# A change to a kernel

A Trainium2 kernel in raw Bass. Each change is traced through the code before it is run; then its result is given, and at the end why.

## The inputs

From the reference program:

~~~python
D_MODEL = 1024
BATCH = 1
SEQ = 512
DEPTH = 1
HEAD_DIM = 64
A_GROUPS = ((128, 1), (512, 4), (2048, 16))
A_HEADS = 4
B_Q_HEADS = 8
B_KV_HEADS = 2
B_GROUP = B_Q_HEADS // B_KV_HEADS
B_WINDOW = 128
C_HEADS = 4
X_HEADS = 4
MEM_LEN = 256
D_FF = -(-8 * D_MODEL // (3 * 256)) * 256
NUM_BUCKETS = 32
MAX_DISTANCE = 2048
BLOCK = 128
N_A_BIAS = len(A_GROUPS) * A_HEADS
N_BIAS_HEADS = N_A_BIAS + B_Q_HEADS
FGATE_BIAS = 3.0
NEG_INF = -1e30
LN_EPS = 1e-5
ALPHA = (2 * DEPTH) ** 0.25
BETA = (8 * DEPTH) ** -0.25
IN_SPLITS = (
    len(A_GROUPS) * A_HEADS * HEAD_DIM,
    len(A_GROUPS) * A_HEADS * HEAD_DIM,
    len(A_GROUPS) * A_HEADS * HEAD_DIM,
    B_Q_HEADS * HEAD_DIM,
    B_KV_HEADS * HEAD_DIM,
    B_KV_HEADS * HEAD_DIM,
    C_HEADS * HEAD_DIM,
    C_HEADS * HEAD_DIM,
    C_HEADS * HEAD_DIM,
    C_HEADS,
    3 * D_MODEL,
)
IN_WIDTH = sum(IN_SPLITS)
SPLIT_POINTS = [int(p) for p in np.cumsum(IN_SPLITS)[:-1]]
~~~

The reference program's inputs, by name, type and shape:

~~~text
x: float32 [1, 512, 1024]
mem: float32 [1, 256, 1024]
w_in: float32 [1, 1024, 6916]
b_in: float32 [1, 6916]
attn_sinks: float32 [1, 8]
w_branch_a: float32 [1, 256, 1024]
w_branch_b: float32 [1, 512, 1024]
w_branch_c: float32 [1, 256, 1024]
w_mix_out: float32 [1, 1024, 1024]
ln1_g: float32 [1, 1024]
ln1_b: float32 [1, 1024]
w_xq: float32 [1, 1024, 256]
w_xkv: float32 [1, 1024, 512]
w_xo: float32 [1, 256, 1024]
ln2_g: float32 [1, 1024]
ln2_b: float32 [1, 1024]
w_ffn_in: float32 [1, 1024, 5632]
w_ffn_out: float32 [1, 2816, 1024]
ln3_g: float32 [1, 1024]
ln3_b: float32 [1, 1024]
rel_bias: float32 [32, 20]
~~~

## The kernel

This version passes the check below. Parts that the changes do not touch are left out, as marked.

~~~python
from contextlib import ExitStack
import numpy as np
import concourse.bass as bass
from concourse import mybir
from concourse.alu_op_type import AluOpType as ALU
F32 = mybir.dt.float32
F32R = mybir.dt.float32r
BF16 = mybir.dt.bfloat16
ACT = mybir.ActivationFunctionType
P = 128
D = 1024
SEQ = 512
MEM = 256
DH = 64
KT = D // P
TT = SEQ // P
N_AH, N_G = 4, 3
N_BH, N_BKV, N_CH, N_XH = 8, 2, 4, 4
D_FF = 2816
# ... lines 20 to 29 left out
GATES = 3844
# ... lines 31 to 75 left out
PF = 79
PO = PF + 2 * (D_FF // P)
P_END = PO + D_FF // P
N_PAIR = D // 256
FF_T = D_FF // P
FF_PAIR = FF_T // 2
FRONT = ([("piece", 18), ("scores", 0), ("piece", 19), ("scores", 1), ("piece", 20), ("scores", 2), ("piece", 21),
          ("scores", 3), ("piece", 22), ("piece", 23), ("piece", 24), ("forward", 0), ("piece", 25), ("piece", 26),
          ("piece", 27), ("back", 0), ("piece", 28), ("piece", 29), ("turns", 0), ("piece", 30)])
# ... lines 85 to 91 stand in the diff
N_TAIL = 6
def products_in_order():
    order = []
    for n in range(N_BLOCK):
# ... lines 96 to 101 left out
        order += [("P6", n), ("P2", n), ("P7", n)]
    return order + [("P4", N_BLOCK - 1), ("P3", N_BLOCK - 1)]
PRODUCT = {key: m for m, key in enumerate(products_in_order())}
LAST = N_BLOCK - 1
def counted(p):
    return p if p < PO else p - 2 * N_BLOCK
# ... lines 108 to 124 left out
def make_jobs():
    jobs = []
    for h in range(N_AH):
        base, pair, part = 2048 * h, h - h % 2, h % 2
        even, odd = head_units(pair), head_units(pair + 1)
# ... lines 130 to 132 left out
        for at, kind, b0, first in ((1, "A1", 896, True), (3, "A2", 1408, False)):
# ... lines 134 to 147 left out
        pair, at = h - h % 2, [2048 * h + a for a in C_AT]
# ... lines 149 to 187 left out
def build_layer(nc, A, out):
# ... lines 189 to 238 left out
    w_f1 = A["w_ffn_in"][0].rearrange("(k p) n -> p k n", p=P)
# ... lines 240 to 243 left out
    with ExitStack() as ctx:
        def sem(name):
            return ctx.enter_context(nc.semaphore(name))
        def sb(name, shape, dt=F32, stack=None):
            return (stack or ctx).enter_context(nc.sbuf_tensor(name, shape, dt))
        sb("pad_base", [P, 96])
        raw = [sb(f"raw{i}", [P, 2048]) for i in range(2)]
        w_hi = [sb(f"w_hi{i}", [P, 1024], F32R) for i in range(2)]
        w_lo = [sb(f"w_lo{i}", [P, 1024], F32R) for i in range(2)]
        xt_hi = sb("xt_hi", [P, KT, SEQ], F32R)
        xt_lo = sb("xt_lo", [P, KT, SEQ], F32R)
# ... lines 255 to 297 left out
        sa = sb("sa", [P, 2, 512])
        ht = sb("ht", [P, 512])
# ... lines 300 to 334 left out
        with ExitStack() as keep:
# ... lines 336 to 345 left out
            with ExitStack() as st:
# ... lines 347 to 349 left out
                with ExitStack() as st2:
                    o_hi = sb("o_hi", [P, KT, SEQ], F32R, st2)
                    sb("pad_v", [P, PAD_V], F32, st2)
                    o_lo = sb("o_lo", [P, KT, SEQ], F32R, st2)
                    m_hi = sb("m_hi", [P, KT, SEQ], F32R, st2)
                    m_lo = sb("m_lo", [P, KT, SEQ], F32R, st2)
                with ExitStack() as st2:
                    x_hi = sb("x_hi", [P, 4, 1024], F32R, st2)
                    sb("pad_x", [P, PAD_V], F32, st2)
                    x_lo = sb("x_lo", [P, 4, 1024], F32R, st2)
# ... lines 360 to 364 left out
                xr = sb("xr", [P, SEQ], F32, st)
                xm = sb("xm", [P, SEQ], F32, st)
                sb("pad_c", [P, 2 * KT * SEQ + PAD_V - N_XH // 2 * MEM - 2 * N_XH * DH - 6 * 1024 - 3 * SEQ], F32, st)
                qx = sb("qx", [P, 2, SEQ], F32, st)
                probx = sb("probx", [P, 2, 2048], F32, st)
                ptx = sb("ptx", [P, PT_SLOTS, 512], F32, st)
                ox_hi = sb("ox_hi", [P, 2, SEQ], F32R, st)
                ox_lo = sb("ox_lo", [P, 2, SEQ], F32R, st)
# ... lines 373 to 380 stand in the diff
        raw_in = [sem(f"raw_in{i}") for i in range(2)]
        first_in = sem("first_in")
        first_hi, first_lo = sem("first_hi"), sem("first_lo")
        hi_done, lo_done, piece_done = sem("hi_done"), sem("lo_done"), sem("piece_done")
# ... lines 385 to 388 left out
        turned, turn_hi, turn_lo = sem("turned"), sem("turn_hi"), sem("turn_lo")
# ... lines 390 to 408 left out
        merge_step, ffn_step = sem("merge_step"), sem("ffn_step")
# ... lines 410 to 412 left out
            sem("rows_done"), sem("y_done"), sem("mean_done"), sem("sq_done"), sem("rstd_done"), sem("norm_done"), sem("gb_in"))
        memkv_out, xq_ps, xq_out, zero_ready = sem("memkv_out"), sem("xq_ps"), sem("xq_out"), sem("zero_ready")
# ... lines 415 to 423 stand in the diff
            sem("seed_done"), sem("u2_done"), sem("u3_done"), sem("c22_done"), sem("c12_done"))
        silu0_done, silu1_done = sem("silu0_done"), sem("silu1_done")
        m0_done, m1_done, hh_done = sem("m0_done"), sem("m1_done"), sem("hh_done")
# ... lines 427 to 471 left out
        def split_slot(p):
# ... lines 473 to 477 left out
            if PF + 2 <= p < PF + 4:
                return c_hi[:, PF + 3 - p, :], c_lo[:, PF + 3 - p, :]
            if p == PO:
                return s1_hi[:, :], s1_lo[:, :]
            if PO + FF_T - N_TAIL <= p < PO + FF_T - 2:
                i = 2 * (p - (PO + FF_T - N_TAIL))
                return (x[:, i:i + 2, :].rearrange("p k c -> p (k c)") for x in (xt_hi, xt_lo))
            return w_hi[p % 2][:, :], w_lo[p % 2][:, :]
        def quarter(x):
            return x[:, :].rearrange("p (k c) -> p k c", k=4)
        def x_sum(j, part):
            if j == 4:
                return (xt_hi, xt_lo)[part][:, 0:4, 256:512]
            return quarter(((s1_hi, s1_lo), (s2_hi, s2_lo), (s3_hi, s3_lo))[j - 1][part])
        def left_operand(kind, part):
            x = (xt_hi, xt_lo)[part]
            if kind == "P1":
                return x[:, 0:4, 0:256]
            if kind == "P2":
                return x[:, 4:8, 0:256]
# ... lines 498 to 504 stand in the diff
        def right_operand(kind, n):
            if kind == "P1":
                return w_quarter(n, 0, 0)
            if kind == "P2":
# ... lines 509 to 511 left out
            if kind == "P5":
                return w_t1[:, :, :]
            if kind == "P7":
# ... lines 515 to 521 stand in the diff
        def bank_b(n):
            return ps[:, 5 + 2 * (n % 2), 0:256]
        def bank_c(n):
            return ps[:, 2 + n % 2, 256:512]
        def held(n):
            return u_a if n % 2 == 0 else ht
        LO, HI = slice(0, 256), slice(256, 512)
        def slot_spent(p):
# ... lines 530 to 541 left out
            if PF <= p < PF + 2:
                return p - 3
            if PF + 2 <= p < PF + 4:
# ... lines 545 to 550 left out
        def raw_piece(p):
            hi, lo = split_slot(p)
            i, slot = piece_place(p)
# ... lines 554 to 573 left out
        def chunk_loads(c):
# ... lines 575 to 582 left out
            if p < PVBC:
                n0 = 256 * (c - 3)
# ... lines 585 to 590 left out
            if c < 13:
                n0 = QB + 256 * (c - 11)
# ... lines 593 to 595 left out
            if c < 16:
                n0 = QC + 256 * (c - 14)
# ... lines 598 to 608 left out
        CG, CM, CF, CO = 16, 32, 40, 40 + 2 * FF_PAIR
# ... lines 610 to 616 left out
        F_IN = [arrive_at[CF - 2], arrive_at[CF - 1]]
        block = ctx.enter_context(nc.Block())
        @block.sync
        def _(sp):
            first_chunk = raw[0][:, :].rearrange("p (k c) -> p k c", k=KT)
            for n, (t, hf) in enumerate(X_TURNS):
                if t < 2:
                    cols = slice(512 * hf, 512 * hf + 512)
                    sp.dma_start(x_nat[:, t, cols], A["x"][0, t * P:(t + 1) * P, cols]).then_inc(x_in[t, hf], 16)
                elif hf == 0:
                    sp.dma_start(x_nat[:, t, :], A["x"][0, t * P:(t + 1) * P, :]).then_inc(x_in[t, hf], 16)
                if n == 0:
                    sp.dma_start(first_chunk[:, 0:4, :], chunk_loads(0)[0][1][:, 0:4, :]).then_inc(first_in, 16)
            sp.dma_start(first_chunk[:, 4:8, :], chunk_loads(0)[0][1][:, 4:8, :]).then_inc(raw_in[0], 16)
            def load(c):
                if c >= 2:
                    sp.wait_ge(lo_done, last_piece(c - 2) + 1)
                for dst, src in chunk_loads(c):
                    sp.dma_start(dst, src).then_inc(raw_in[c % 2], 16)
            load(1)
            for i in range(3):
                rows = slice(N_BUCKETS * i, N_BUCKETS * i + N_BUCKETS)
                sp.dma_start(one_hot[rows, :], A["one_hot"]).then_inc(table_src, 16)
                sp.dma_start(rel[rows, :], A["rel_bias"]).then_inc(table_src, 16)
            for dst, src in ((b_rows[0:30, :], A["b_in"][0:1, 0:30 * P].rearrange("a (n p) -> (a n) p", p=P)),
# ... lines 642 to 647 left out
                sp.dma_start(dst, src).then_inc(small_in, 16)
            def tables(tab, rows, h0, nh, width, cols):
                for a in range(0, P, ROW_COPIES):
                    src = bass.AP(rows, h0 * ROW_COPIES * width + P - 1 - a,
                                  [[width - 1, ROW_COPIES], [ROW_COPIES * width, nh], [1, cols]])
                    sp.dma_start(tab[a:a + ROW_COPIES, h0:h0 + nh, :], src).then_inc(table_in, 16)
            for c in range(2, CG):
                load(c)
                if c == TAB_A_AFTER:
                    sp.wait_ge(seg_out, 16 * 4)
                    sp.wait_ge(mem_turned, 4)
# ... lines 659 to 663 left out
                if c == 3:
                    sp.dma_start(mem_nat[:, :, :], A["mem"][0].rearrange("(m p) n -> p m n", p=P)).then_inc(mem_in, 16)
            for i in range(N_PAIR):
                for q in range(4):
                    sp.wait_ge(lo_done, i * 8 + (PG + 2 * q - 2))
                    k8 = raw[q % 2][:, :].rearrange("p (k c) -> p k c", k=KT)
                    if q < 3:
                        n0 = GATES + q * D + i * 256
                        sp.dma_start(k8, w_in[:, :, n0:n0 + 256]).then_inc(raw_in[q % 2], 16)
                    else:
                        for w, (k0, k1) in zip(w_br, ((0, 2), (2, 6), (6, 8))):
                            sp.dma_start(k8[:, k0:k1, :], w[:, :, i * 256:(i + 1) * 256]).then_inc(raw_in[1], 16)
            for c in range(CM, CF):
                load(c)
                if c == CM:
                    sp.wait_ge(o_ab_lo, N_OUT_AB)
                    sp.wait_ge(o_lo_done, KT - N_OUT_AB)
                    sp.dma_start(resid[:, :, :], A["x"][0].rearrange("(t p) n -> p t n", p=P)).then_inc(resid_in, 16)
                    for i, w in enumerate(("ln1_g", "ln1_b")):
                        sp.dma_start(gb[:, i, :], A[w][0:1, :].to_broadcast([P, D])).then_inc(gb_in, 16)
# ... lines 684 to 701 stand in the diff
                if n < 2:
                    sp.wait_ge(op_lo, PRODUCT["P3", LAST - 1 + n] + 1)
                else:
                    sp.wait_ge(lo_done, counted(PO + 2 * n - 2))
                sp.dma_start(raw[n % 2][:, :].rearrange("p (k c) -> p k c", k=2),
                             w_f2[:, 2 * n:2 * n + 2, :]).then_inc(raw_in[n % 2], 16)
                if n == 1:
                    sp.wait_ge(prod_done, PRODUCT["P6", LAST] + 1)
                    for i, w in enumerate(("ln3_g", "ln3_b")):
                        sp.dma_start(gb[:, i, :], A[w][0:1, :].to_broadcast([P, D])).then_inc(gb_in, 16)
            for t in range(TT - 1):
                sp.wait_ge(norm_done, 2 * TT + t + 1)
                sp.dma_start(out[0, t * P:(t + 1) * P, :], resid[:, t, :]).then_inc(stored, 16)
            for c in range(2):
                sp.wait_ge(norm_done, 3 * TT + c)
                cols = slice(512 * c, 512 * c + 512)
                sp.dma_start(out[0, (TT - 1) * P:, cols], resid[:, TT - 1, cols]).then_inc(stored, 16)
            sp.wait_ge(stored, 16 * (TT + 1))
        @block.gpsimd
        def _(pool):
# ... lines 722 to 748 left out
            for i in range(2):
                pool.tensor_copy(rel_part[:, i, :], left).then_inc(pool_step, 1)
                pool.wait_ge(pool_step, steps + 2 + 2 * i)
                pool.tensor_tensor(rel_left[:, i, :], left, rel_part[:, i, :], ALU.subtract).then_inc(pool_step, 1)
# ... lines 753 to 784 left out
            for m in range(N_OUT_AB):
# ... lines 786 to 791 left out
                pool.tensor_tensor(o_lo[:, m, :], qk[:, OUT_TILES[m], :], o_hi[:, m, :].bitcast(F32),
                                   ALU.subtract).then_inc(o_ab_lo, 1)
            def widen_cross(pair):
                c = stat_col("X", 2 * pair, 0)
                pool.wait_ge(rsum_ready, N_OUT - N_AH + pair + 1)
                if pair:
                    pool.wait_ge(recip_ps, N_OUT - N_AH + 1)
# ... lines 799 to 818 stand in the diff
                t = n % TT
                if n == TT:
# ... lines 821 to 827 stand in the diff
                pool.tensor_tensor(rstd[:, t:t + 1], var[:, t:t + 1], half[:, 0:1], ALU.pow).then_inc(rstd_done, 1)
        @block.scalar
        def _(act):
            def split(p):
                c = chunk_of(p)
                act.wait_ge(raw_in[c % 2], arrive_at[c])
                if p == PO:
                    act.wait_ge(prod_done, PRODUCT["P5", LAST] + 1)
                elif PO < p < PO + 3 or PO + FF_T - N_TAIL <= p < PO + FF_T - 2:
                    act.wait_ge(prod_done, PRODUCT["P7", LAST] + 1 if p == PO + 1 else len(PRODUCT))
                elif p >= 2:
                    act.wait_ge(piece_done, counted(slot_spent(p)) if p < PO else counted(slot_spent(p) + 2) - 2)
                src, hi, _ = raw_piece(p)
                act.copy(hi, src).then_inc(hi_done, 1)
            def turn_drain(n, count):
                t, hf = n // 2, n % 2
                act.wait_ge(turned, count + 1)
                act.copy(xt_hi[:, 4 * hf:4 * hf + 4, t * P:(t + 1) * P],
                         ps[:, 2 * t + hf, :].rearrange("p (k c) -> p k c", k=4)).then_inc(turn_hi, 1)
            def first_split(q):
                act.wait_ge(first_in, 16)
                cols = slice(512 * q, 512 * q + 512)
                act.copy(w_hi[0][:, cols], raw[0][:, cols]).then_inc((first_hi, hi_done)[q], 1)
            def x_drain(n):
                t, hf = X_TURNS[n]
                act.wait_ge(turned, n + 1)
                act.copy(xt_hi[:, 4 * hf:4 * hf + 4, t * P:(t + 1) * P],
# ... lines 855 to 871 left out
            def pt_drain(n):
                if pt_count(n)[0] is pt_act:
# ... lines 874 to 878 left out
                    act.copy(turned_probs(n)[:, 0:w], ps[:, turn_bank(n), 0:w]).then_inc(pt_act, 1)
            def first_part(k):
                act.wait_ge(av_done, acc_end[2 * k] + 1)
                half_ = acc_half("A0", k)
                act.copy(qk[half_, k // 2, :], ps[half_, acc_bank(2 * k), :]).then_inc(acc_act, 1)
            def recip_copy(k):
                act.wait_ge(recip_ps, k - N_AH + 1)
                act.wait_ge(acc_dve, k - 1)
                act.copy(qk[:, T_RECIP + k % 2, :], ps[:, recip_bank(k), :]).then_inc(recip_out, 1)
            def cross_recip(pair):
# ... lines 889 to 891 left out
                act.copy(xr[:, :], ps[:, X_RECIP[pair], :]).then_inc(recip_out, 1)
            def cross_hi(u):
                cols = slice(256 * (u % 2), 256 * (u % 2) + 256)
                act.wait_ge(xm_done, u + 1)
                act.copy(ox_hi[:, u // 2, cols], xm[:, cols]).then_inc(ox_hi_done, 1)
# ... lines 897 to 956 left out
            def gate_iteration(i, last, first=False):
                for q in range(8):
# ... lines 959 to 964 left out
                    if q < 6:
                        br, b = q // 2, q % 2
                        act.wait_ge(piece_done, i * 8 + (p + 1))
                        act.activation(sg[:, q, :], ps[:, q, :], ACT.Sigmoid,
                                       bias=bias_t[:, bass.ds(i * 2 + (30 + 8 * br + b), 1)]).then_inc(sig_done, 1)
            def gate_split(i, q, wrap):
                p = PG + q
                c = q // 2
                slot = c % 2
                base = arrive_at[CG - 2 + slot]
                within = {0: 16, 1: 16, 2: 32, 3: 64}[c]
                act.wait_ge(raw_in[slot], (i + wrap) * G_ARR[slot] + (base + within))
                act.wait_ge(piece_done, (i + wrap) * 8 + (p - 1))
                v = raw[slot][:, :].rearrange("p (k c) -> p k c", k=KT)[:, :, (q % 2) * P:(q % 2 + 1) * P]
                act.copy(w_hi[p % 2][:, :].rearrange("p (k c) -> p k c", k=KT), v).then_inc(hi_done, 1)
# ... lines 980 to 1017 left out
            split(PF)
# ... lines 1019 to 1021 left out
            split(PF + 1)
# ... lines 1023 to 1031 left out
            split(PF + 2)
            split(PF + 3)
            square(TT + 2)
# ... lines 1035 to 1050 stand in the diff
                    return
                m = PRODUCT[kind, n]
# ... lines 1053 to 1084 stand in the diff
                act.activation(sa[:, 0, HI], bank_c(n), ACT.Silu).then_inc(silu0_done, 1)
            def silu_second(n):
# ... lines 1087 to 1102 stand in the diff
                    hold_u3(n - 1)
                    op_round("P3", n - 1)
# ... lines 1105 to 1132 stand in the diff
                    sum_round(4)
            split(PO)
            hold_u3(LAST)
# ... lines 1136 to 1138 left out
            round_second(LAST // 2)
# ... lines 1140 to 1144 left out
        def _(dve):
# ... lines 1146 to 1150 left out
            def f32(ap):
                return ap.bitcast(F32)
            def rest_of(p):
                dve.wait_ge(hi_done, counted(p) + 1)
                src, hi, lo = raw_piece(p)
                dve.tensor_tensor(lo, src, f32(hi), ALU.subtract).then_inc(lo_done, 1)
            def turn_drain(n, count):
# ... lines 1158 to 1160 left out
                dve.tensor_tensor(xt_lo[at], ps[:, 2 * t + hf, :].rearrange("p (k c) -> p k c", k=4),
                                  f32(xt_hi[at]), ALU.subtract).then_inc(turn_lo, 1)
            def first_rest(q):
                dve.wait_ge((first_hi, hi_done)[q], 1)
                cols = slice(512 * q, 512 * q + 512)
                dve.tensor_tensor(w_lo[0][:, cols], raw[0][:, cols], f32(w_hi[0][:, cols]),
                                  ALU.subtract).then_inc((first_lo, lo_done)[q], 1)
            def x_drain(n):
# ... lines 1169 to 1171 left out
                dve.tensor_tensor(xt_lo[at], ps[:, X_BANK[n], :].rearrange("p (k c) -> p k c", k=4),
                                  f32(xt_hi[at]), ALU.subtract).then_inc(turn_lo, 1)
# ... lines 1174 to 1181 left out
            def drain_piece(p):
                if p == PV0 + 1:
                    dve.wait_ge(piece_done, p + 1)
                    for b in range(2):
                        dve.tensor_tensor(va[:, 2 * b:2 * b + 2, 0:256], ps[:, b, :].rearrange("p (t c) -> p t c", t=2),
                                          bv[:, 0:256].unsqueeze(1).broadcast_to([P, 2, 256]), ALU.add).then_inc(proj_out, 1)
                elif p == PV12 + 3:
                    dve.wait_ge(piece_done, p + 1)
                    for t in range(TT):
                        dve.tensor_tensor(va[:, t, 256:768], ps[:, 2 + t, :], bv[:, 256:768], ALU.add).then_inc(proj_out, 1)
                elif PQA <= p < PVBC:
                    n = p - PQA
                    dve.wait_ge(piece_done, p + 1)
                    bank = (6, 7, 0, 1)[n % 4]
                    if n < 6:
# ... lines 1197 to 1200 left out
                        dve.tensor_scalar(dst, src, bias_t[:, n:n + 1], SCALE, ALU.add, ALU.mult).then_inc(proj_out, 1)
                    else:
# ... lines 1203 to 1205 left out
                        dve.tensor_scalar(dst, src, bias_t[:, n:n + 1], None, ALU.add).then_inc(proj_out, 1)
                elif p == PVBC + 3:
                    dve.wait_ge(piece_done, p + 1)
# ... lines 1209 to 1422 left out
            def gate_rest(i, q, wrap):
                p = PG + q
                slot = (q // 2) % 2
# ... lines 1426 to 1523 left out
            def memory_key_out(n):
                dve.wait_ge(piece_done, PKX + n + 1)
                dve.tensor_copy(kx[:, n, :], ps[:, n, 0:MEM]).then_inc(memkv_out, 1)
            def query_out(half_t, n):
                if half_t == 0:
                    dve.wait_ge(xq_ps, n + 1)
                else:
                    dve.wait_ge(piece_done, PXQ + n + 1)
# ... lines 1532 to 1569 left out
            dve.wait_ge(piece_done, PVX + 2)
# ... lines 1571 to 1576 left out
            rest_of(PF)
# ... lines 1578 to 1581 left out
            rest_of(PF + 1)
# ... lines 1583 to 1594 left out
            rest_of(PF + 2)
# ... lines 1596 to 1599 left out
            rest_of(PF + 3)
            norm_gamma(TT + 3)
# ... lines 1602 to 1617 stand in the diff
            def op_rest(kind, n):
                if n > LAST:
                    return
                m = PRODUCT[kind, n]
                dve.wait_ge(op_hi, m + 1)
# ... lines 1623 to 1629 stand in the diff
            def weight_t4(n):
                dve.wait_ge(op_lo, PRODUCT["P6", n] + 1)
                dve.tensor_tensor(w_t2[:, :, :], w_quarter(n, 1, 0), w_t2[:, :, :], ALU.subtract).then_inc(t4_done, 1)
            def add_c22(n):
                dve.wait_ge(u3_done, n + 1)
                dve.tensor_tensor(held(n)[:, HI], bank_b(n), held(n)[:, HI], ALU.add).then_inc(c22_done, 1)
            def add_c12(n):
                dve.wait_ge(prod_done, PRODUCT["P3", n] + 1)
                dve.wait_ge(u2_done, n + 1)
                dve.tensor_tensor(held(n)[:, LO], bank_b(n), held(n)[:, LO], ALU.add).then_inc(c12_done, 1)
            def times_left(j):
                dve.wait_ge(prod_done, PRODUCT["P2", 2 * j + 1] + 1)
                dve.wait_ge(silu0_done, 2 * j + 1)
                dve.tensor_tensor(sa[:, 0, LO], bank_a(1), sa[:, 0, LO], ALU.mult).then_inc(m0_done, 1)
            def times_right(j):
                dve.wait_ge(prod_done, PRODUCT["P4", 2 * j + 1] + 1)
                dve.wait_ge(silu0_done, 2 * j + 2)
                dve.tensor_tensor(sa[:, 0, HI], bank_c(1), sa[:, 0, HI], ALU.mult).then_inc(m0_done, 1)
            def times_second(j):
                dve.wait_ge(c22_done, 2 * j + 2)
                dve.wait_ge(c12_done, 2 * j + 2)
# ... lines 1651 to 1658 stand in the diff
                odd, j = n % 2, n // 2 - 1
                if n:
                    add_c22(n - 1)
                    op_rest("P3", n - 1)
                weight_t2(n)
# ... lines 1664 to 1673 stand in the diff
                op_rest("P1", n + 1)
                if not odd and n:
                    hidden_rest(j, 0)
                    times_second(j)
                op_rest("P4", n)
# ... lines 1679 to 1704 stand in the diff
            op_rest("P3", LAST)
            times_right(LAST // 2)
# ... lines 1707 to 1721 left out
        def _(pe):
            def mm3(dst, a_hi, a_lo, b_hi, b_lo, start, stop):
                pe.matmul(dst, a_hi, b_hi, start=start, stop=False)
                pe.matmul(dst, a_lo, b_hi, start=False, stop=False)
                return pe.matmul(dst, a_hi, b_lo, start=False, stop=stop)
            def tile_piece(p, bank, a_hi=xt_hi, a_lo=xt_lo, cols=slice(0, SEQ), at=0, signal=True, ks=range(KT)):
                wh, wl = (w.rearrange("p (k c) -> p k c", k=KT) for w in split_slot(p))
                n = cols.stop - cols.start
                for k in ks:
                    ins = mm3(ps[:, bank, at:at + n], wh[:, k, :], wl[:, k, :], a_hi[:, k, cols], a_lo[:, k, cols],
                              k == 0, k == KT - 1)
                if signal:
                    ins.then_inc(piece_done, 1)
# ... lines 1735 to 1739 left out
            def v_piece(p, k0, nk, cols, place, pick, x_hi=xt_hi, x_lo=xt_lo, tiles=TT):
                s = p % 2
                wh, wl = (w[s][:, 0:nk * cols].rearrange("p (k c) -> p k c", k=nk) for w in (w_hi, w_lo))
# ... lines 1743 to 1748 left out
                ins.then_inc(piece_done, 1)
# ... lines 1750 to 1756 left out
            def turn_x(n):
                t, hf = X_TURNS[n]
                pe.wait_ge(x_in[(t, hf) if t < 2 else (t, 0)], 16)
                if n >= 6:
                    pe.wait_ge(turn_lo, n - 6 + 1)
# ... lines 1762 to 1765 left out
            def values(p, t):
                pe.wait_ge(turn_lo, X_TURNS.index((t, p)) + 1)
# ... lines 1768 to 1778 left out
            for q in range(2):
                pe.wait_ge((first_hi, hi_done)[q], 1)
# ... lines 1781 to 2001 left out
            def gate_iteration(i, first=False):
# ... lines 2003 to 2015 left out
                for b in range(2):
# ... lines 2017 to 2023 left out
                    wh, wl = (w[p % 2][:, :].rearrange("p (k c) -> p k c", k=KT) for w in (w_hi, w_lo))
# ... lines 2025 to 2171 left out
            for q in range(2):
                pe.wait_ge(lo_done, PF + q + 1)
                pe.wait_ge(turn_lo, 4 * TT + q + 1)
# ... lines 2175 to 2178 left out
            pe.wait_ge(turn_lo, 4 * TT + 4)
            for q in range(2):
                by_part(q, xt_lo, range(KT), 0)
            for q in range(2, 4):
                pe.wait_ge(lo_done, PF + q + 1)
# ... lines 2184 to 2189 left out
            pe.wait_ge(turn_lo, 4 * TT + 8)
            by_part(0, xt_lo, range(KT), 256).then_inc(piece_done, 1)
            for q in range(1, 4):
                tile_piece(PF + q, q, cols=slice(256, 512), at=256)
            def product(kind, n):
                m = PRODUCT[kind, n]
                pe.wait_ge(op_lo, m + 1)
                if n == 0 and kind in ("P5", "P6", "P7", "P3"):
                    pe.wait_ge(sum_lo, {"P5": 1, "P6": 2, "P7": 3, "P3": 4}[kind])
# ... lines 2199 to 2207 left out
                elif kind == "P7":
# ... lines 2209 to 2215 left out
                dst = (bank_a if kind in ("P1", "P2") else bank_b if kind in ("P5", "P3") else bank_c)(n)
                clear = kind in ("P1", "P5")
                for k in range(4):
                    pe.matmul(dst, w_h[:, k, :], x_h[:, k, :], start=clear and k == 0, stop=False, skip_group_check=True)
# ... lines 2220 to 2225 stand in the diff
                    product("P4", n - 1)
                product("P5", n)
# ... lines 2228 to 2230 left out
                product("P2", n)
                product("P7", n)
            product("P4", LAST)
            product("P3", LAST)
            for k in range(FF_T - N_TAIL):
                pe.wait_ge(lo_done, counted(PO + k) + 1)
                pe.wait_ge(h_done, k + 1)
                for t in OUT_ORDER:
# ... lines 2239 to 2246 left out
                    for n in range(2):
                        ins = rows_part(PO + k, k, t, n, h_hi, h_lo, k == 0, False)
                ins.then_inc(piece_done, 1)
            for t in range(TT):
                rows_tail(PO, FF_T, N_TAIL, t, h_hi, h_lo, lambda k: pe.wait_ge(h_done, k + 1))
def v_piece_two(pe, p, w_hi, w_lo, x_hi, x_lo, ps, k0, tiles, place, mm3, pick, part=range(4)):
    wh, wl = (w[p % 2][:, :].rearrange("p (k c) -> p k c", k=4) for w in (w_hi, w_lo))
# ... lines 2254 to 2278 left out
~~~

## The check

Each version is built for the chip and then run in the instruction-level simulator with its race detector on. The run must end, and the outputs must be finite and agree with the reference within bounds. A version can fail by a data race, a semaphore race, a deadlock, NaN or inf, wrong values, a read of memory that it has not written, or a refusal by the build. The simulator fills memory that was never written with NaN and refuses most reads of bytes that still belong to an earlier tile. The race detector takes semaphore waits and drains, with what follows from them, as order. Queue order serves between TensorE's matmuls and transposes, except in the row-tile case below; on another engine it does not order a compute instruction's write after an earlier compute instruction's read, whatever the distance. It also counts as data races, when nothing orders them, two engines on one PSUM bank and 32-partition quadrant, reads included; two matmuls from different row tiles of one tiling mode into one bank and quadrant; and two Pool instructions in which different Q7 cores both read or both write the same 16 partitions, the cores being counted from each operand's start partition. A wait on an engine's compute instruction covers its earlier compute instructions. Most reads of SBUF or PSUM bytes last written under another tensor's name are refused, padding included.

## Change 1, to the kernel above

~~~diff
--- before.py
+++ after.py
@@ -85,7 +85,9 @@
 AMID_SCORES = 24
 GATE_AHEAD = 2
 OUT_ORDER = [0, 2, 1, 3]
-N_BLOCK = 2 * (D_FF // P // 2 - 1)
+N_WHOLE = 2
+H_WHOLE = 2 * N_WHOLE
+N_BLOCK = 2 * (D_FF // P // 2 - N_WHOLE)
 X_TURNS = [(0, 0), (1, 0), (0, 1), (1, 1), (2, 0), (2, 1), (3, 0), (3, 1)]
 X_BANK = (2, 3, 4, 5, 6, 7, 2, 3)
 BY_HALVES = (TT, TT + 1)
@@ -373,8 +375,8 @@
             with ExitStack() as st:
                 h_hi = sb("h_hi", [P, FF_T, SEQ], F32R, st)
                 with ExitStack() as st2:
-                    sb("hold_h", [P, 6 * SEQ], F32, st2)
-                    sums = sb("sums", [P, 8, 4, 256], F32, st2)
+                    sb("hold_h", [P, 8 * SEQ], F32, st2)
+                    sums = sb("sums", [P, 7, 4, 256], F32, st2)
                 h_lo = sb("h_lo", [P, FF_T, SEQ], F32R, st)
                 s3_hi = sb("s3_hi", [P, D], F32R, st)
         ps = ctx.enter_context(nc.psum_tensor("ps", [P, 8, 512], F32))
@@ -415,9 +417,7 @@
         xm_done, ox_hi_done, oxl_done = sem("xm_done"), sem("ox_hi_done"), sem("oxl_done")
         silu_done, h_done = sem("silu_done"), sem("h_done")
         half_in = [sem(f"half_in{i}") for i in range(2)]
-        left_sum, sum_done, sum3_done, sum_hi, sum_lo = (
-            sem("left_sum"), sem("sum_done"), sem("sum3_done"), sem("sum_hi"), sem("sum_lo"))
-        right_sum = sem("right_sum")
+        x_kept, x_whole, sum_done, sum_hi, sum_lo = sem("x_kept"), sem("x_whole"), sem("sum_done"), sem("sum_hi"), sem("sum_lo")
         t1_done, t2_done, t3_done, t4_done = sem("t1_done"), sem("t2_done"), sem("t3_done"), sem("t4_done")
         op_hi, op_lo, prod_done = sem("op_hi"), sem("op_lo"), sem("prod_done")
         seed_done, u2_done, u3_done, c22_done, c12_done = (
@@ -498,7 +498,7 @@
             if kind == "P4":
                 return x[:, 4:8, 256:512]
             return x_sum({"P5": 1, "P6": 2, "P7": 3, "P3": 4}[kind], part)
-        F11, F12, F21, F22, SUM1, SUM2, SUM3, SUM4 = (sums[:, i, :, :] for i in range(8))
+        F11, F12, F21, SUM1, SUM2, SUM3, SUM4 = (sums[:, i, :, :] for i in range(7))
         def w_quarter(n, row, col):
             k8 = raw[n % 2][:, :].rearrange("p (k c) -> p k c", k=KT)
             return k8[:, 4 * row:4 * row + 4, P * col:P * col + P]
@@ -515,7 +515,7 @@
                 return w_quarter(n, 0, 1)
             return w_t2[:, :, :]
         def op_slot(m, part):
-            w = (w_hi, w_lo)[part][m % 4 // 2]
+            w = (w_hi, w_lo)[part][(m + 2) % 4 // 2]
             return quarter(w[:, 512 * (m % 2):512 * (m % 2) + 512])
         def bank_a(n):
             return ps[:, 4 + 2 * (n % 2), 0:256]
@@ -684,18 +684,20 @@
             sp.wait_ge(norm_done, TT)
             for i, w in enumerate(("ln2_g", "ln2_b")):
                 sp.dma_start(gb[:, i, :], A[w][0:1, :].to_broadcast([P, D])).then_inc(gb_in, 16)
-            for q in range(2):
-                sp.wait_ge(lo_done, PF + 2 * q - 2)
-                sp.dma_start(raw[q][:, :].rearrange("p (k c) -> p k c", k=KT),
-                             w_f1[:, :, q * D_FF:q * D_FF + 256]).then_inc(raw_in[q], 16)
+            for i in range(N_WHOLE):
+                for q in range(2):
+                    sp.wait_ge(lo_done, i * 4 + (PF + 2 * q - 2))
+                    n0 = i * 256 + q * D_FF
+                    sp.dma_start(raw[q][:, :].rearrange("p (k c) -> p k c", k=KT),
+                                 w_f1[:, :, n0:n0 + 256]).then_inc(raw_in[q], 16)
             for n in range(N_BLOCK):
                 q = n % 2
                 if n < 2:
-                    sp.wait_ge(lo_done, PF + 2 * q + 2)
+                    sp.wait_ge(lo_done, 4 * N_WHOLE + PF + 2 * q - 2)
                 else:
                     sp.wait_ge(op_lo, PRODUCT["P3", n - 2] + 1)
                 k8 = raw[q][:, :].rearrange("p (k c) -> p k c", k=KT)
-                n0 = (1 + n // 2) * 256 + q * D_FF
+                n0 = (N_WHOLE + n // 2) * 256 + q * D_FF
                 sp.dma_start(k8[:, 0:4, :], w_f1[:, 0:4, n0:n0 + 256]).then_inc(half_in[q], 16)
                 sp.dma_start(k8[:, 4:8, :], w_f1[:, 4:8, n0:n0 + 256]).then_inc(raw_in[q], 16)
             for n in range(FF_PAIR):
@@ -799,20 +801,13 @@
                 by_head = rsum[:, c:c + 2 * TT].rearrange("p (h t) -> p t h", t=TT)
                 pool.tensor_copy(xw[:, :, :].rearrange("p t (h d) -> p t h d", h=2),
                                  by_head.unsqueeze(3).to_broadcast([P, TT, 2, DH])).then_inc(recip_wide, 1)
-            def left_sums():
-                pool.wait_ge(turn_lo, 4 * TT + 4)
-                pool.tensor_tensor(F11, xt_hi[:, 0:4, LO].bitcast(F32), xt_lo[:, 0:4, LO].bitcast(F32), ALU.add).then_inc(left_sum, 1)
-                pool.tensor_tensor(F12, xt_hi[:, 4:8, LO].bitcast(F32), xt_lo[:, 4:8, LO].bitcast(F32), ALU.add).then_inc(left_sum, 1)
-                pool.wait_ge(left_sum, 1)
-                pool.wait_ge(right_sum, 1)
-                pool.tensor_tensor(SUM3, F11, F21, ALU.subtract).then_inc(sum3_done, 1)
             def weight_sums(n):
                 pool.wait_ge(half_in[n % 2], 16 * (1 + n // 2))
                 if n:
                     pool.wait_ge(t2_done, n)
                     pool.wait_ge(op_lo, PRODUCT["P5", n - 1] + 1)
                 pool.tensor_tensor(w_t1[:, :, :], w_quarter(n, 0, 1), w_quarter(n, 0, 0), ALU.subtract).then_inc(t1_done, 1)
-                pool.wait_ge(raw_in[n % 2], F_IN[n % 2] + 16 * (2 + n // 2))
+                pool.wait_ge(raw_in[n % 2], F_IN[n % 2] + 16 * (N_WHOLE + 1 + n // 2))
                 pool.wait_ge(t1_done, n + 1)
                 pool.tensor_tensor(w_quarter(n, 0, 1), w_quarter(n, 1, 1), w_quarter(n, 0, 1), ALU.subtract).then_inc(t3_done, 1)
             for n in range(3 * TT):
@@ -821,7 +816,6 @@
                     widen_cross(0)
                     widen_cross(1)
                 if n == 2 * TT:
-                    left_sums()
                     for b in range(N_BLOCK):
                         weight_sums(b)
                 pool.wait_ge(var_done, n + 1)
@@ -1035,16 +1029,25 @@
             square(TT + 3)
             turn_tile(2, 2)
             turn_tile(2, 3)
-            def first_silu(q):
-                act.wait_ge(piece_done, PF + q + 1)
+            def ffn_split(i, q):
+                p = PF + q
+                slot = q // 2
+                act.wait_ge(raw_in[slot], F_IN[slot] + 16 * (i + 1))
+                act.wait_ge(piece_done, 4 * i + p - 1)
+                v = raw[slot][:, :].rearrange("p (k c) -> p k c", k=KT)[:, :, (q % 2) * P:(q % 2 + 1) * P]
+                act.copy(w_hi[p % 2][:, :].rearrange("p (k c) -> p k c", k=KT), v).then_inc(hi_done, 1)
+            def first_silu(i, q):
+                act.wait_ge(piece_done, 4 * i + PF + q + 1)
+                if i:
+                    act.wait_ge(h_done, 2 * i)
                 act.activation(sa[:, q, :], ps[:, q, :], ACT.Silu).then_inc(silu_done, 1)
+            def keep_x(t):
+                at = slice(P * (t - 2), P * (t - 2) + P)
+                act.copy(F21[:, :, at], ps[:, 2 * t, :].rearrange("p (k c) -> p k c", k=4)).then_inc(x_kept, 1)
             def sum_round(j):
-                if j == 3:
-                    act.wait_ge(sum3_done, 1)
-                else:
-                    act.wait_ge(sum_done, min(j, 3))
+                act.wait_ge(sum_done, j + 1)
                 if j == 4:
-                    act.wait_ge(piece_done, PF + 4)
+                    act.wait_ge(piece_done, PF + 4 * N_WHOLE)
                 act.copy(x_sum(j, 0), (SUM1, SUM2, SUM3, SUM4)[j - 1]).then_inc(sum_hi, 1)
             def op_round(kind, n):
                 if n > LAST:
@@ -1053,32 +1056,32 @@
                 if kind == "P1":
                     act.wait_ge(half_in[n % 2], 16 * (1 + n // 2))
                 elif kind in ("P2", "P3"):
-                    act.wait_ge(raw_in[n % 2], F_IN[n % 2] + 16 * (2 + n // 2))
+                    act.wait_ge(raw_in[n % 2], F_IN[n % 2] + 16 * (N_WHOLE + 1 + n // 2))
                 else:
                     act.wait_ge({"P5": t1_done, "P6": t2_done, "P7": t3_done, "P4": t4_done}[kind], n + 1)
                 if m >= 4:
                     act.wait_ge(prod_done, m - 3)
                 else:
-                    act.wait_ge(piece_done, PF + 2)
+                    act.wait_ge(piece_done, PF + 4 * N_WHOLE - (m < 2))
                 act.copy(op_slot(m, 0), right_operand(kind, n)).then_inc(op_hi, 1)
             def seed(n):
                 act.wait_ge(prod_done, PRODUCT["P1", n] + 1)
                 if n < 2:
-                    act.wait_ge(h_done, n + 1)
+                    act.wait_ge(h_done, H_WHOLE - 1 + n)
                 elif n % 2:
                     act.wait_ge(m0_done, 2 * (n // 2))
                 act.copy(bank_c(n), bank_a(n)).then_inc(seed_done, 1)
             def hold_u2(n):
                 act.wait_ge(prod_done, PRODUCT["P6", n] + 1)
                 if n % 2:
-                    act.wait_ge(h_done, 2 * (n // 2) + 2)
+                    act.wait_ge(h_done, H_WHOLE + 2 * (n // 2))
                 act.copy(held(n)[:, LO], bank_c(n)).then_inc(u2_done, 1)
             def hold_u3(n):
                 act.wait_ge(prod_done, PRODUCT["P7", n] + 1)
                 act.copy(held(n)[:, HI], bank_c(n)).then_inc(u3_done, 1)
             def silu_left(n):
                 act.wait_ge(prod_done, PRODUCT["P2", n] + 1)
-                act.wait_ge(h_done, n + 1)
+                act.wait_ge(h_done, H_WHOLE + n - 1)
                 act.activation(sa[:, 0, LO], bank_a(n), ACT.Silu).then_inc(silu0_done, 1)
             def silu_right(n):
                 act.wait_ge(prod_done, PRODUCT["P4", n] + 1)
@@ -1087,16 +1090,16 @@
                 act.wait_ge(c22_done, n + 1)
                 act.wait_ge(c12_done, n + 1)
                 if n == 0:
-                    act.wait_ge(h_done, 2)
+                    act.wait_ge(h_done, H_WHOLE)
                 else:
                     act.wait_ge(m1_done, n // 2)
                 act.activation(sa[:, 1, :], u_a[:, :], ACT.Silu).then_inc(silu1_done, 1)
             def round_first(j):
                 act.wait_ge(m0_done, 2 * j + 2)
-                act.copy(h_hi[:, 2 * j + 2, :], sa[:, 0, :]).then_inc(hh_done, 1)
+                act.copy(h_hi[:, H_WHOLE + 2 * j, :], sa[:, 0, :]).then_inc(hh_done, 1)
             def round_second(j):
                 act.wait_ge(m1_done, j + 1)
-                act.copy(h_hi[:, 2 * j + 3, :], ht[:, :]).then_inc(hh_done, 1)
+                act.copy(h_hi[:, H_WHOLE + 2 * j + 1, :], ht[:, :]).then_inc(hh_done, 1)
             def ffn_block(n):
                 odd, j = n % 2, n // 2 - 1
                 if n:
@@ -1105,28 +1108,35 @@
                 seed(n)
                 op_round("P6", n)
                 if odd:
+                    silu_left(n - 1)
                     silu_right(n - 1)
                 op_round("P2", n)
                 op_round("P7", n)
+                if odd and n > 1:
+                    round_second(j)
                 if not odd and n:
                     round_first(j)
                 hold_u2(n)
                 op_round("P1", n + 1)
                 if odd:
                     silu_second(n - 1)
-                else:
-                    silu_left(n)
                 op_round("P4", n)
                 op_round("P5", n + 1)
-                if not odd and n:
-                    round_second(j)
-            first_silu(0)
+            keep_x(2)
+            keep_x(3)
+            first_silu(0, 0)
+            first_silu(0, 1)
+            ffn_split(1, 0)
             sum_round(1)
-            first_silu(1)
+            ffn_split(1, 1)
+            first_silu(1, 0)
             sum_round(2)
+            ffn_split(1, 2)
+            first_silu(1, 1)
+            sum_round(3)
+            ffn_split(1, 3)
             op_round("P1", 0)
             op_round("P5", 0)
-            sum_round(3)
             for n in range(N_BLOCK):
                 ffn_block(n)
                 if n == 0:
@@ -1602,16 +1612,29 @@
             norm_end(TT + 3)
             turn_tile(2, 2)
             turn_tile(2, 3)
-            def first_hidden(b):
-                dve.wait_ge(piece_done, PF + b + 3)
-                dve.wait_ge(silu_done, b + 1)
-                if b:
-                    dve.wait_ge(h_done, 1)
+            def ffn_rest(i, q):
+                p = PF + q
+                slot, w = q // 2, p % 2
+                dve.wait_ge(hi_done, 4 * i + p + 1)
+                v = raw[slot][:, :].rearrange("p (k c) -> p k c", k=KT)[:, :, (q % 2) * P:(q % 2 + 1) * P]
+                dve.tensor_tensor(w_lo[w][:, :].rearrange("p (k c) -> p k c", k=KT), v,
+                                  f32(w_hi[w][:, :]).rearrange("p (k c) -> p k c", k=KT), ALU.subtract).then_inc(lo_done, 1)
+            def first_hidden(i, b):
+                f = 2 * i + b
+                dve.wait_ge(piece_done, 4 * i + PF + b + 3)
+                dve.wait_ge(silu_done, f + 1)
+                if f:
+                    dve.wait_ge(h_done, f)
                 dve.tensor_tensor(ht[:, :], ps[:, 2 + b, :], sa[:, b, :], ALU.mult).then_inc(ffn_step, 1)
-                dve.wait_ge(ffn_step, 2 * b + 1)
-                dve.tensor_copy(h_hi[:, b, :], ht[:, :]).then_inc(ffn_step, 1)
-                dve.wait_ge(ffn_step, 2 * b + 2)
-                dve.tensor_tensor(h_lo[:, b, :], ht[:, :], f32(h_hi[:, b, :]), ALU.subtract).then_inc(h_done, 1)
+                dve.wait_ge(ffn_step, 2 * f + 1)
+                dve.tensor_copy(h_hi[:, f, :], ht[:, :]).then_inc(ffn_step, 1)
+                dve.wait_ge(ffn_step, 2 * f + 2)
+                dve.tensor_tensor(h_lo[:, f, :], ht[:, :], f32(h_hi[:, f, :]), ALU.subtract).then_inc(h_done, 1)
+            def first_sum(t):
+                at = slice(P * (t - 2), P * (t - 2) + P)
+                dve.wait_ge(x_kept, t - 1)
+                dve.tensor_tensor(SUM1[:, :, at], ps[:, 2 * t + 1, :].rearrange("p (k c) -> p k c", k=4), F21[:, :, at],
+                                  ALU.add).then_inc(sum_done, 1)
             def sum_rest(j):
                 dve.wait_ge(sum_hi, j)
                 dve.tensor_tensor(x_sum(j, 1), (SUM1, SUM2, SUM3, SUM4)[j - 1], f32(x_sum(j, 0)), ALU.subtract).then_inc(sum_lo, 1)
@@ -1623,7 +1646,7 @@
                 dve.tensor_tensor(op_slot(m, 1), right_operand(kind, n), f32(op_slot(m, 0)), ALU.subtract).then_inc(op_lo, 1)
             def weight_t2(n):
                 dve.wait_ge(t1_done, n + 1)
-                dve.wait_ge(raw_in[n % 2], F_IN[n % 2] + 16 * (2 + n // 2))
+                dve.wait_ge(raw_in[n % 2], F_IN[n % 2] + 16 * (N_WHOLE + 1 + n // 2))
                 if n:
                     dve.wait_ge(op_lo, PRODUCT["P4", n - 1] + 1)
                 dve.tensor_tensor(w_t2[:, :, :], w_quarter(n, 1, 1), w_t1[:, :, :], ALU.subtract).then_inc(t2_done, 1)
@@ -1651,8 +1674,8 @@
                 dve.wait_ge(silu1_done, j + 1)
                 dve.tensor_tensor(ht[:, :], ht[:, :], sa[:, 1, :], ALU.mult).then_inc(m1_done, 1)
             def hidden_rest(j, second):
-                f = 2 * j + 2 + second
-                dve.wait_ge(hh_done, f - 1)
+                f = H_WHOLE + 2 * j + second
+                dve.wait_ge(hh_done, 2 * j + second + 1)
                 dve.tensor_tensor(h_lo[:, f, :], ht[:, :] if second else sa[:, 0, :], f32(h_hi[:, f, :]),
                                   ALU.subtract).then_inc(h_done, 1)
             def ffn_block(n):
@@ -1664,10 +1687,10 @@
                 op_rest("P6", n)
                 if not odd and n:
                     times_right(j)
+                op_rest("P2", n)
+                op_rest("P7", n)
                 if odd and n > 1:
                     hidden_rest(j, 1)
-                op_rest("P2", n)
-                op_rest("P7", n)
                 weight_t4(n)
                 if n:
                     add_c12(n - 1)
@@ -1679,26 +1702,33 @@
                 op_rest("P5", n + 1)
                 if odd:
                     times_left(n // 2)
-            dve.wait_ge(turn_lo, 4 * TT + 8)
-            dve.tensor_tensor(F21, f32(xt_hi[:, 0:4, HI]), f32(xt_lo[:, 0:4, HI]), ALU.add).then_inc(right_sum, 1)
-            dve.tensor_tensor(F22, f32(xt_hi[:, 4:8, HI]), f32(xt_lo[:, 4:8, HI]), ALU.add).then_inc(right_sum, 1)
-            dve.wait_ge(right_sum, 2)
-            dve.tensor_tensor(SUM1, F21, F22, ALU.add).then_inc(sum_done, 1)
-            dve.wait_ge(left_sum, 2)
-            dve.wait_ge(sum_done, 1)
+            dve.wait_ge(turn_lo, 4 * TT + 4)
+            dve.tensor_tensor(F11, f32(xt_hi[:, 0:4, LO]), f32(xt_lo[:, 0:4, LO]), ALU.add).then_inc(x_whole, 1)
+            dve.tensor_tensor(F12, f32(xt_hi[:, 4:8, LO]), f32(xt_lo[:, 4:8, LO]), ALU.add).then_inc(x_whole, 1)
+            first_sum(2)
+            first_sum(3)
+            dve.wait_ge(sum_done, 2)
+            dve.wait_ge(x_whole, 2)
             dve.tensor_tensor(SUM2, SUM1, F11, ALU.subtract).then_inc(sum_done, 1)
-            dve.wait_ge(sum_done, 2)
+            dve.tensor_tensor(SUM3, F11, F21, ALU.subtract).then_inc(sum_done, 1)
+            dve.wait_ge(sum_done, 4)
             dve.tensor_tensor(SUM4, F12, SUM2, ALU.subtract).then_inc(sum_done, 1)
+            first_hidden(0, 0)
+            ffn_rest(1, 0)
+            first_hidden(0, 1)
             sum_rest(1)
-            first_hidden(0)
+            ffn_rest(1, 1)
+            sum_rest(2)
+            ffn_rest(1, 2)
+            first_hidden(1, 0)
+            ffn_rest(1, 3)
+            sum_rest(3)
             op_rest("P1", 0)
             op_rest("P5", 0)
-            sum_rest(2)
             for n in range(N_BLOCK):
                 ffn_block(n)
                 if n == 0:
-                    first_hidden(1)
-                    sum_rest(3)
+                    first_hidden(1, 1)
                     sum_rest(4)
             rest_of(PO)
             add_c22(LAST)
@@ -2220,6 +2250,16 @@
                     pe.matmul(dst, w_l[:, k, :], x_h[:, k, :], start=False, stop=False, skip_group_check=True)
                     ins = pe.matmul(dst, w_h[:, k, :], x_l[:, k, :], start=False, stop=k == 3, skip_group_check=True)
                 ins.then_inc(prod_done, 1)
+            for q in range(4):
+                if q == 0:
+                    pe.wait_ge(silu_done, 2)
+                if q == 2:
+                    pe.wait_ge(h_done, 2)
+                pe.wait_ge(lo_done, 4 + PF + q + 1)
+                wh, wl = (w[(PF + q) % 2][:, :].rearrange("p (k c) -> p k c", k=KT) for w in (w_hi, w_lo))
+                for k in range(KT):
+                    ins = mm3(ps[:, q, :], wh[:, k, :], wl[:, k, :], xt_hi[:, k, :], xt_lo[:, k, :], k == 0, k == KT - 1)
+                ins.then_inc(piece_done, 1)
             for n in range(N_BLOCK):
                 product("P1", n)
                 if n:
~~~

### Trace

1. Hunks in order.
- Constants: N_WHOLE=2, H_WHOLE=4, N_BLOCK 20→18. `counted` subtracts 36, which matches PO−(PF+8)=44−8.
- `hold_h` 8·SEQ, `sums` 7 quarters; new semaphores `x_kept`, `x_whole`; F22 dropped.
- `op_slot`: m=0,1 go to w[1], m=2,3 to w[0].
- SP loads two whole pairs into raw[q]; block offsets shift.
- Pool: `left_sums` removed, `raw_in` counts +16.
- ACT: new `ffn_split`, `first_silu(i,q)`, `keep_x`; `h_done` counts shifted; `silu_left`, `round_second` moved; new prologue.
- DVE: new `ffn_rest`, `first_hidden(i,b)`, `first_sum`; new prologue; `hidden_rest(j,1)` moved later.
- PE: four whole pieces PF+4..PF+7 into banks 0–3.

2. Aliasing. `sums` overlays h_hi tiles 8..21 (4096+7168 = 22·512 words, same total as before). F11 is tiles 8–9, SUM4 tiles 20–21. `round_first(0)` writes tile 4 in block 2, after `sum_round(4)`. Tiles 0–3 lie in `hold_h`. No overlap in time.

3. SP. For i=1 the waits are `lo_done` ≥ PF+2 and PF+4, the rests of the old raw[0] and raw[1] contents. Blocks n=0,1 wait PF+6 and PF+8, which `ffn_rest(1,1)` and `ffn_rest(1,3)` produce. `ffn_split` waits F_IN+32; block n waits F_IN+16·(3+n//2). The counts agree with the loads.

4. ACT prologue in order: keep_x(2), keep_x(3), first_silu(0,0), first_silu(0,1), ffn_split(1,0), sum_round(1), ffn_split(1,1), first_silu(1,0), sum_round(2), ffn_split(1,2), first_silu(1,1), sum_round(3), ffn_split(1,3). Needs:
- first_silu(0,q): `piece_done` PF+q+1.
- ffn_split(1,q): `piece_done` PF+3+q.
- first_silu(1,0): `piece_done` PF+5, `h_done` 2. first_silu(1,1): PF+6.
- sum_round(j): `sum_done` j+1. Two `first_sum` give 2, SUM2 gives 3, SUM3 4, SUM4 5. Correct.

5. DVE prologue against step 4, looking for a cycle. first_hidden(0,0) needs PF+3 and silu 1. ffn_rest(1,0) needs `hi_done` PF+5, from ffn_split(1,0). first_hidden(0,1) needs PF+4 and gives `h_done` 2. sum_rest(1), ffn_rest(1,1) follow; PE q=0 and q=1 need `lo_done` PF+5, PF+6. first_silu(1,0) is met, sum_round(2) feeds sum_rest(2). ffn_split(1,2) needs PF+5, ffn_rest(1,2) gives `lo_done` PF+7, PE q=2 gives PF+7. first_hidden(1,0) needs PF+7 and silu 3. ffn_split(1,3) needs PF+6, ffn_rest(1,3) gives PF+8. No cycle.

6. Are banks 0–3 free for the new PE pieces? q=0 waits `silu_done` 2 (readers of banks 0,1); q=2 waits `h_done` 2 (readers of 2,3). `sa` rewrite by first_silu(1,q) waits `h_done` 2. Weight slots: PF=79, so p%2 is 1,0,1,0. ffn_split(1,2) rewrites w[1] after `piece_done` PF+5, and the rest that read w_hi[1] precedes that piece through `lo_done`. Closed.

7. `keep_x(t)` reads bank 2t: bank 4 for t=2, bank 6 for t=3, with no wait of its own. It follows ACT's `turn_tile(2,2)`, `turn_tile(2,3)`, whose `turn_drain` waits `turned` and reads banks 4,5,6,7, so the PE writes are ordered before it. DVE's `turn_drain` also reads each bank: `ps[:, 2 * t + hf, :]` into xt_lo, incrementing `turn_lo`; it reads xt_hi, so it follows ACT's drain of that bank (its wait is in the left-out lines). Is DVE's read of bank 4 or 6 ordered before ACT's `keep_x` read of the same bank? ACT's printed `turn_drain` waits only `turned`. `keep_x` has no `turn_lo` wait. DVE reaches `first_sum`, which waits `x_kept`, only after its own drains, so its drains are not ordered after `keep_x` either. The Trainium skill, "PSUM — Partial Sum Buffer", states that two engines on one bank and quadrant collide, read against read included, and the check counts it.

8. Can a chain through PE close step 7? ACT's last wait before `keep_x` is `turned` for n=7 (tile 3, hf 1, bank 7). For that to cover DVE's drain of bank 6 (n=6), PE's transpose into bank 7 would have to wait `turn_lo` for n=6. The body of `turn_tile` and PE's transposes are left out. The printed PE code waits `turn_lo, 4 * TT + 8` only before `by_part(0, ...)`, which gives `piece_done` PF+1; ACT first waits on that in first_silu(0,0), after both `keep_x`. So on the printed lines `keep_x(3)` on bank 6, issued straight after ACT's bank-7 drain, is unordered with DVE's bank-6 drain, and `keep_x(2)` likewise with DVE's bank-4 drain. All 128 partitions are touched by both.

9. `first_sum(t)` reads bank 2t+1 on DVE. It waits `x_kept` t−1, an ACT instruction after ACT's drains of banks 5 and 7, which covers them. The later P1 write of bank 4 waits `op_lo` 1, after ACT's `op_round`, behind `keep_x`. F11, F12 read the LO columns after `turn_lo` 4·TT+4. SUM1 = F21 + right half of tiles 2,3, the former F22; values agree. SUM4 waits `sum_done` 4, covering SUM2.

10. `op_round` for m<2 waits PF+7 and writes w[1], last read by piece q=2; m=2,3 wait PF+8 for w[0]. `sum_round(4)` overwrites xt_hi[0:4,HI] after PF+8. `seed(0)` writes bank 2 after `h_done` 3, from first_hidden(1,0). `seed(1)` writes bank 3 after `h_done` 4, from first_hidden(1,1) following block 0. Closed.

11. Steady state. `h_done` after `hidden_rest(j,0)` is 5+2j, after `hidden_rest(j,1)` 6+2j. `hold_u2(3)` waits 6: DVE block 3 runs `hidden_rest(0,1)` after op_rest P7, needing `hh_done` 2 from `round_second(0)`, which precedes `hold_u2(3)`. `silu_left(2)` in block 3 waits 5, given in block 2. `silu_left(0)` waits 3; sa[0] was read by first_hidden(1,0). For n=17, j=7: wait 20 = 6+14. `silu0_done` order left, right is kept. Is bank_a(n−1) overwritten before the delayed `silu_left`? P1(n+1) waits `op_lo` behind `op_round("P1", n+1)`, which ACT issues after `silu_left`; the order holds only if a wait covers it, and PE's kind-specific waits are left out. `round_first(8)` in the tail is also left out. Any fault here comes later than step 8.

12. Forecast. The prologue has no cycle and counts agree. The first fault met is the pair in steps 7–8: `keep_x` on ACT and DVE's `turn_drain` reading banks 4 and 6 with no semaphore between them, which is unordered on every schedule unless an unseen line waits on `turn_lo`. The expected report is a PSUM bank conflict, a data race.

Verdict before the run: it fails with a data race (chance of passing: 22 in 100).

### Result

The version failed with a data race.

~~~text
PsumBankConflict: PSUM bank conflict (core 0): Activation READ(ps) and the earlier DVE READ(ps) both use PSUM bank 4, partitions 0-31, and nothing orders them: the earlier instruction is DVE instruction #604 and engine Activation is only synchronized with DVE instructions through #603.
Prior Instruction I-3084 : DVE TensorTensor wait:S[turn_hi]>=21 out=[dt.float32r@xt_lo_set+256:[[4096, 128], [512, 4], [1, 128]]] in=[dt.float32@ps_set+2048:[[4096, 128], [1, 512]], dt.float32@xt_hi_set+256:[[4096, 128], [512, 4], [1, 128]]] op=AluOpType.subtract  update:S[turn_lo]++1
Current Instruction I-1358 : ACT TensorCopy out=[dt.float32@sums_set+2048:[[7168, 128], [256, 4], [1, 128]]] in=[dt.float32@ps_set+2048:[[4096, 128], [1, 512]]]  update:S[x_kept]++1
~~~

## Trying a fix

Steps 7 and 8 found this: I-1358 is `keep_x(2)`, and I-3084, DVE #604 with `turn_hi` at 21, is the bank 4 drain. `keep_x` must wait `turn_lo` 21 for bank 4 and, the same slip, 23 for bank 6.

~~~diff
--- before.py
+++ after.py
@@ -1044,4 +1044,5 @@
             def keep_x(t):
                 at = slice(P * (t - 2), P * (t - 2) + P)
+                act.wait_ge(turn_lo, 4 * TT + 2 * t + 1)
                 act.copy(F21[:, :, at], ps[:, 2 * t, :].rearrange("p (k c) -> p k c", k=4)).then_inc(x_kept, 1)
             def sum_round(j):
~~~

The new wait asks for `turn_lo` 21 and 23, the increments of DVE's drains of banks 4 and 6. DVE issues both before `first_sum` waits on `x_kept`, so no cycle appears. No count or space changes. The remaining risk is a second fault that this one hid, in left-out lines or in the moved steady-state calls; the moved `silu_left` stays ahead of `op_round("P1", n + 1)`, whose `op_lo` chain guards its bank. Passing is more likely than not. Chance of passing: 80 in 100.

The patched version passed the check.

The pass confirms that the two waits order `keep_x` after VectorE's drains of banks 4 and 6 and bring no deadlock; the patched version was not run on a chip. The patch cures the fault and keeps the whole change. It gives up the overlap of each copy with VectorE's drain of the same bank. The message never named bank 6, so no run tested the wait for 23 alone. No other printed place needs the wait.

## Why change 1 failed

The rule, from the check and the Trainium skill, "PSUM — Partial Sum Buffer": two engines on one bank and 32-partition quadrant must be ordered, read against read included. Before the change, ScalarE's next printed PSUM read after `turn_tile(2, 3)` was `first_silu(0)`, in bank 0, behind a `piece_done` wait that follows TensorE's wait for `turn_lo` 24. On trn2 the same page reports that overlapping reads raise `PSUM_COLLISION` and mostly return wrong data, so a chip is harmed whenever the two overlap in time.

The trace in hindsight. Step 7 found the pair and step 8 decided it by finding no printed chain through TensorE. Both rested on left-out lines, and the message settles them for bank 4: no unseen wait covers that drain. The bank 6 pair for t=3 is not in the message; it likely raced too, and the patched version orders it with the wait for 23. Step 8 is wrong in one detail: `keep_x(3)` does not come straight after ScalarE's bank 7 drain, since `keep_x(2)` stands between them; that copy waits on nothing, so the finding is unchanged.

Step 2 is false in its tensor: `h_hi` stays allocated while `hold_h` and `sums` are placed after it, so `sums` overlays tiles 8 to 21 of `h_lo`, not of `h_hi`. Its conclusion stands, since `hidden_rest(2, 0)` first writes `h_lo` tile 8 in block 6, after `sum_rest(4)`.

Step 11 left open the delayed `silu_left` against P1(n+1), which the printed lines close: `product` waits `op_lo`, `op_rest` waits `op_hi`, and ScalarE issues that `op_round` after `silu_left`, so the wait covers it. It also left open the tail's `round_first(8)`, which rests on left-out lines. The patched version keeps that code, so the check finds no fault in either.

To carry over. When a change adds a read of a PSUM bank that another engine also drains, find the semaphore that orders the new read and that engine's read, one before the other; following the same engine's own drain orders it only against the TensorE write.
